# A change to a kernel

A Trainium2 kernel in raw Bass. Each change is traced through the code before it is run; then its result is given, and at the end why.

## The inputs

From the reference program:

~~~python
D_MODEL = 1024
BATCH = 1
SEQ = 128
DEPTH = 1
DEC_BATCH = 1
DEC_SEQ = 2048
PAST_LEN = 256
GRID_W = 64
MIX_POOL = D_MODEL // 2
POOL_WINDOWS = (2, 4, 8, 16)
N_POOL_GROUPS = len(POOL_WINDOWS)
POOL_GROUP_CH = MIX_POOL // N_POOL_GROUPS
SSD_INNER = D_MODEL - MIX_POOL
SSD_HEAD_DIM = 64
SSD_HEADS = SSD_INNER // SSD_HEAD_DIM
SSD_GROUPS = 2
SSD_STATE = 128
CONV_K = 5
CHUNK = 128
CONV_DIM = SSD_INNER + 2 * SSD_GROUPS * SSD_STATE
D_IN_PROJ = MIX_POOL + SSD_INNER + CONV_DIM + 2 * SSD_HEADS
N_EXPERTS = 16
EXPERT_FF = D_MODEL
CAPACITY_FACTOR = 2
N_MOD = 6
POS_BASE = 10000.0
EPS = 1e-6
kernel_name = 'hybrid_pool_ssd_ec_diffusion_step'
~~~

The reference program's inputs, by name, type and shape:

~~~text
x_prompt: float32 [1, 128, 1024]
x_sample: float32 [1, 2048, 1024]
state_ssm_fwd: float32 [1, 1, 8, 64, 128]
state_ssm_bwd: float32 [1, 1, 8, 64, 128]
c: float32 [1, 1024]
c_ctx: float32 [1024]
norm_mix_g: float32 [1, 1024]
w_ada: float32 [1, 1024, 6144]
b_ada: float32 [1, 6144]
w_in: float32 [1, 1024, 2064]
pool_w: float32 [1, 4, 128, 128]
pool_scale: float32 [1, 512]
conv_w: float32 [1, 5, 1024]
conv_b: float32 [1, 1024]
a_log_fwd: float32 [1, 8]
a_log_bwd: float32 [1, 8]
dt_bias_fwd: float32 [1, 8]
dt_bias_bwd: float32 [1, 8]
d_skip: float32 [1, 8]
ssm_norm_g: float32 [1, 512]
w_out: float32 [1, 1024, 1024]
norm_ffn_g: float32 [1, 1024]
w_router: float32 [1, 1024, 16]
w_gate: float32 [1, 16, 1024, 1024]
w_up: float32 [1, 16, 1024, 1024]
w_down: float32 [1, 16, 1024, 1024]
final_norm_g: float32 [1024]
~~~

## The kernel

This version passes the check below. Parts that the changes do not touch are left out, as marked.

~~~python
from contextlib import ExitStack
import numpy as np
import concourse.bass as bass
from concourse import mybir
F32 = mybir.dt.float32
F32R = mybir.dt.float32r
BF16 = mybir.dt.bfloat16
I32 = mybir.dt.int32
U32 = mybir.dt.uint32
ALU = mybir.AluOpType
ACT = mybir.ActivationFunctionType
AX_X = mybir.AxisListType.X
# ... lines 13 to 17 left out
NT = T // P
# ... lines 19 to 32 left out
C_LAT, C_CTX, G_MIX, G_FFN, G_FIN, G_SSM, S_POOL, B_CONV, W_CONV = 0, 8, 16, 24, 32, 40, 44, 48, 56
# ... lines 34 to 36 left out
SH_A, SC_A, G_A, SH_M, SC_M, G_M = (n * KD for n in range(6))
# ... lines 38 to 40 left out
def over_tiles(eng, count, tasks, lead=2):
# ... lines 42 to 44 left out
    def step(t, b, j):
# ... lines 46 to 52 left out
    for t in range(lo):
        step(t, t % 2, t // 2)
    if hi > lo:
        with eng.Fori(lo // 2, hi // 2) as j:
            step(j * 2, 0, j)
            step(j * 2 + 1, 1, j)
    for t in range(hi, count + lag_most):
        if hi > lo or t >= lo:
            step(t, t % 2, t // 2)
# ... lines 62 to 69 left out
        self.eng, self.sem = eng, sem
# ... lines 71 to 88 left out
class Kit:
# ... lines 90 to 96 left out
    def sem(self, name):
        Kit.used.append(self.dma_sem(name))
# ... lines 99 to 111 left out
NB, NB_FIRST = 12, 4
STRIP = 32
CHUNK_TILES = (3, 3, 3, 4, 4)
CHUNK_LAST = tuple(sum(CHUNK_TILES[:m + 1]) - 1 for m in range(5))
CHUNKS = [(P * (CHUNK_LAST[m] + 1 - n), P * n) for m, n in enumerate(CHUNK_TILES)]
NM = len(CHUNKS)
def pieces(t0, n):
    if t0 < CTX:
        return [(0, CTX - t0, U_CTX + t0), (CTX - t0, n - (CTX - t0), U_LAT)]
    return [(0, n, U_LAT + t0 - CTX)]
# ... lines 122 to 127 left out
Z_AT = 10
def column_of(kind, n):
    return {"dt": 2048, "conv": 1024 + P * n, "z": 512 + P * n, "pool": P * n}[kind]
def slot_of(kind, n):
    return {"conv": 8 + n, "z": 4 + n, "pool": n}[kind]
def early_group(m, q):
    return NM * 0 + 4 * m + q
def steady_group(j, m):
    return 4 * NM + NM * j + m
def bank_of(s):
    return 5 + s % 3 if s < 4 * NM else (5, 6, 7, 0)[(s - 4 * NM) % 4]
# ... lines 139 to 143 left out
def early_order():
    events, turned = [], 2
    for m in range(NM):
        while turned < NT and turned <= CHUNK_LAST[m] + 1:
            events.append(("turn", turned))
            turned += 1
        for q in range(4):
            events.append(("product", m, q))
            if q == 2:
                events.append(("dt_turn", m))
            if m + 1 < NM and turned < NT and turned <= CHUNK_LAST[m + 1] + 1:
                events.append(("turn", turned))
                turned += 1
    return events
def front(nc, g, io):
    with ExitStack() as ctx:
# ... lines 160 to 169 left out
        for buf in range(3):
            if buf == 2:
                whalf = shared("whalf", [P, KD // 2, 512])
            whi.append(k.sb(f"whi{buf}", [P, KD, P], F32R))
            wraw.append(shared(f"wraw{buf}", [P, KD, P]))
            wlo.append(k.sb(f"wlo{buf}", [P, KD, P], F32R))
# ... lines 176 to 211 left out
        macro_done, u_done, dt_turned, dt_copied = sems("macro_done", "u_done", "dt_turned", "dt_copied")
        z_stored = k.dma_sem("z_stored")
        pads_zero, conv_chain, conv_done, silu_done = sems("pads_zero", "conv_chain", "conv_done", "silu_done")
        acc_stored, u_stored = k.dma_sems("acc_stored", 2), k.dma_sems("u_stored", 2)
# ... lines 216 to 220 left out
        late_stored = k.dma_sem("late_stored")
        w_in = io["w_in"][0].rearrange("(k p) n -> p k n", p=P)
        w_ada = io["w_ada"][0].rearrange("(k p) n -> p k n", p=P)
        mixed = io["mixed"]
# ... lines 225 to 248 left out
        def _(sp):
# ... lines 250 to 281 left out
            def load_half():
                nonlocal half
# ... lines 284 to 287 left out
                else:
                    sp.wait_ge(macro_done, 4 * NM)
# ... lines 290 to 292 left out
            for j, (kind, n) in enumerate(STEADY):
                if j < 2:
                    sp.wait_ge(macro_done, early_group(NM - 1, 1 + j) + 1)
                else:
                    sp.wait_ge(macro_done, steady_group(j - 1, 0))
                load_w(w_buffer(j), column_of(kind, n))
# ... lines 299 to 303 left out
                    load_half()
                    load_half()
            while half < NHALF:
                load_half()
            sp.wait_ge(z_stored, 16 * (NM + 1))
            sp.wait_ge(pmm_done, 20)
            sp.dma_start(acc[:, 0, U_CTX:U_CTX + CTX], mixed[4, :, 0:CTX]).then_inc(z_back, 16)
            sp.dma_start(acc[:, 0, U_LAT:U_END], mixed[4, :, CTX:T]).then_inc(z_back, 16)
        @block.gpsimd
        def _(pool):
            pool.memset(g.ident[:, :], 0.0).then_inc(ones_made, 1)
            pool.memset(g.ones[:, :], 1.0).then_inc(ones_made, 1)
            pool.memset(ones_row[:, :], 1.0).then_inc(ones_made, 1)
            pool.memset(g.eps[:, :], EPS).then_inc(ones_made, 1)
            pool.memset(scond[:, :, :], 0.0).then_inc(ones_made, 1)
            pool.wait_ge(ones_made, 5)
            pool.affine_select(out=g.ident[:, :], in_=g.ident[:, :], compare_op=ALU.not_equal, fill=1.0,
                               base=0, pattern=[[-1, P]], channel_multiplier=1).then_inc(consts_made, 1)
            pool.affine_select(out=g.tri_le[:, :], in_=g.ones[:, :], compare_op=ALU.is_ge, fill=0.0,
                               base=0, pattern=[[1, P]], channel_multiplier=-1).then_inc(consts_made, 1)
            pool.affine_select(out=g.tri_ge[:, :], in_=g.ones[:, :], compare_op=ALU.is_ge, fill=0.0,
                               base=0, pattern=[[-1, P]], channel_multiplier=1).then_inc(consts_made, 1)
            for b in range(2):
                for lo, hi in ((0, U_CTX), (U_CTX + CTX, U_LAT), (U_END, UW)):
                    pool.memset(u[:, b, lo:hi], 0.0).then_inc(pads_zero, 1)
            def store_x(i):
                if i == 0:
                    pool.wait_ge(x_loaded[0], 16)
                else:
                    pool.wait_ge(pos_added, i)
                pool.dma_start(io["resid"][P * i:P * i + P, :], xin[:, i % 2, :]).then_inc(xs_stored[i % 2], 16)
            def store_z(m):
                pool.wait_ge(u_done, early_group(m, 3) + 1)
                t0, n = CHUNKS[m]
                at = 0
                for n1 in ((CTX, n - CTX) if m == 0 else (n,)):
                    pool.dma_start(mixed[4, :, t0 + at:t0 + at + n1], zst[:, at:at + n1]).then_inc(z_stored, 16)
                    at += n1
# ... lines 342 to 348 stand in the diff
            def store(kind, n, b, src, sem, ready):
                s, v = ready
                pool.wait_ge(s, v)
                slot = slot_of(kind, n)
                pool.dma_start(mixed[slot, :, 0:CTX], src[:, b, U_CTX:U_CTX + CTX]).then_inc(sem, 16)
                pool.dma_start(mixed[slot, :, CTX:T], src[:, b, U_LAT:U_END]).then_inc(sem, 16)
            for t in range(8):
                store("conv", t, t % 2, acc, acc_stored[t % 2], (silu_done, t + 1))
            for p in range(3):
                store("pool", p, p % 2, u, u_stored[p % 2], (pool_evac, 5 * (p + 1)))
            store("z", 1, 0, u, u_stored[0], (u_done, steady_group(Z_AT, NM)))
# ... lines 360 to 373 stand in the diff
                b = i % 2
                pe.wait_ge(xn_done, i + 1)
                if i == 1:
                    pe.wait_ge(cols_copied, 3)
                if i >= 2:
                    pe.wait_ge(ht_act, i - 1)
                    pe.wait_ge(ht_dve, i - 1)
                for kk in range(KD):
                    ins = pe.transpose(ps_t[b][:, kk, :], xn[:, b, P * kk:P * kk + P], g.ident[:, :])
                ins.then_inc(xt_done, 1)
            def group(s, m, buf):
                t0, n = CHUNKS[m]
                r = bank_before(s)
                if r is not None:
                    pe.wait_ge(u_done, r + 1)
                out = bank_of(s)
                if buf is None:
                    for kk in range(KD):
                        for q, h in enumerate((hhi, hlo)):
                            mm = pe.matmul(ps[0:2 * HH, out, 0:n], dtw[:, kk, :], h[:, kk, t0:t0 + n],
                                           start=(kk == 0 and q == 0), stop=(kk == KD - 1 and q == 1))
                else:
                    for kk in range(KD):
                        for q, (wt, h) in enumerate(((whi, hhi), (whi, hlo), (wlo, hhi))):
                            mm = pe.matmul(ps[:, out, 0:n], wt[buf][:, kk, :], h[:, kk, t0:t0 + n],
                                           start=(kk == 0 and q == 0), stop=(kk == KD - 1 and q == 2))
                mm.then_inc(macro_done, 1)
            def dt_turn(m):
                pe.wait_ge(sel_made, 2)
                pe.wait_ge(u_done, early_group(m, 0) + 1)
                for q in range(CHUNK_TILES[m]):
                    i = CHUNKS[m][0] // P + q
                    mm = pe.matmul(ps_dt[:, HH * i:HH * i + HH], zst[0:2 * HH, P * q:P * q + P], sel_dt[:, :],
                                   start=True, stop=True)
                mm.then_inc(dt_turned, 1)
            def pool_products(p):
                pe.wait_ge(p_done, p + 1)
                for m, (n, uo) in enumerate(POOL_CHUNKS):
# ... lines 412 to 414 left out
                    pe.matmul(ps[:, 1 + x % 2, 0:n], poolw[:, p, :], acc[:, P_IN[p], uo:uo + n],
# ... lines 416 to 453 left out
            for what, *at in order:
                if what == "turn":
                    turn(at[0])
                elif what == "dt_turn":
                    dt_turn(at[0])
                else:
                    m, q = at
                    if q == 0:
                        pe.wait_ge(lo_done, CHUNK_LAST[m] + 1)
# ... lines 463 to 466 left out
                    group(early_group(m, q), m, q - 1 if q else None)
            h = 0
            for j, (kind, n) in enumerate(STEADY):
                pe.wait_ge(wlo_done[w_buffer(j)], w_count(j))
                for m in range(NM):
                    group(steady_group(j, m), m, w_buffer(j))
# ... lines 473 to 482 left out
        def _(act):
# ... lines 484 to 493 left out
            def spread(i):
                b = i % 2
                act.wait_ge(x_loaded[b], 16 * (i // 2) + 16)
                if i:
                    act.wait_ge(pos_added, i)
                if i >= 2:
                    act.wait_ge(xt_done, i - 1)
                    act.wait_ge(rstd_done, i - 1)
                act.activation(xn[:, b, :], xin[:, b, :], ACT.Square, accum_out=stat[:, b, 0:1]).then_inc(ssq_done, 1)
                act.wait_ge(ssq_done, i + 1)
                act.activation(stat[:, b, 1:2], stat[:, b, 0:1], ACT.Sqrt, bias=g.eps[:, 0:1], scale=1.0 / D
                               ).then_inc(std_done, 1)
            def split_x(i):
                b, v = i % 2, 0 if i == 0 else 1
                cols = slice(P * i, P * i + P)
                act.wait_ge(xt_done, i + 1)
                if i == 0:
                    act.wait_ge(mod_chain, 3)
                for kk in range(4):
                    ins = act.activation(ht[:, kk, cols], ps_t[b][:, kk, :], ACT.Identity,
                                         scale=g.scale_a[:, kk, v:v + 1], bias=g.mod[:, SH_A + kk, v:v + 1])
                ins.then_inc(ht_act, 1)
                act.wait_ge(ht_act, i + 1)
                act.wait_ge(ht_dve, i + 1)
                act.activation(hhi[:, :, cols], ht[:, :, cols], ACT.Copy).then_inc(hi_done, 1)
            def split_w(buf, nth):
                act.wait_ge(w_loaded[buf], 16 * nth)
                act.activation(whi[buf][:, :, :], wraw[buf][:, :, :], ACT.Copy).then_inc(whi_done[buf], 1)
            def copy_out(s, m, dst_u, func=ACT.Copy):
                act.wait_ge(macro_done, s + 1)
                for po, pn, uo in pieces(*CHUNKS[m]):
                    ins = act.activation(dst_u[:, uo:uo + pn], ps[:, bank_of(s), po:po + pn], func)
                ins.then_inc(u_done, 1)
            def early_out(m, q):
                s, n = early_group(m, q), CHUNKS[m][1]
                if q == 0:
                    if m:
                        act.wait_ge(z_stored, 16 * (m + 1))
                    act.wait_ge(macro_done, s + 1)
                    act.activation(zst[0:2 * HH, 0:n], ps[0:2 * HH, bank_of(s), 0:n], ACT.Copy).then_inc(u_done, 1)
                elif q == 3:
                    act.wait_ge(dt_turned, m + 1)
                    act.wait_ge(macro_done, s + 1)
                    act.activation(zst[:, 0:n], ps[:, bank_of(s), 0:n], ACT.Copy).then_inc(u_done, 1)
                else:
                    if m == 0:
                        act.wait_ge(pads_zero, 6)
                    copy_out(s, m, u[:, q - 1, :])
            spread(0)
# ... lines 543 to 572 stand in the diff
                act.wait_ge(conv_done, t + 1)
                act.activation(acc[:, t % 2, U_CTX:U_END], acc[:, t % 2, U_CTX:U_END], ACT.Silu).then_inc(silu_done, 1)
            def pool_out(p):
                for m, (n, uo) in enumerate(POOL_CHUNKS):
                    x = 5 * p + m
                    act.wait_ge(pmm_done, x + 1)
                    act.activation(u[:, p % 2, uo:uo + n], ps[:, 1 + x % 2, 0:n], ACT.Copy,
                                   scale=g.cols[:, S_POOL + p:S_POOL + p + 1]).then_inc(pool_evac, 1)
            def row_out(n):
                act.wait_ge(half_done, 2 * n + 2)
                if n:
                    act.wait_ge(row_turned, n)
# ... lines 585 to 604 stand in the diff
                    act.wait_ge(conv_done, 7 + n)
                elif kind == "pool":
                    act.wait_ge(u_stored[n % 2], 32)
                else:
                    act.wait_ge(u_stored[(n + 1) % 2], 64 + 32 * (n // 3))
                for m in range(NM):
                    copy_out(steady_group(j, m), m, u[:, j % 2, :], ACT.Silu if kind == "z" else ACT.Copy)
                    if m == 3 and 1 <= j <= NB - NB_FIRST:
                        row_out(j - 1)
                if kind == "conv":
                    conv_silu(n - 1)
                if kind == "z" and n == 2:
                    act.wait_ge(z_back, 32)
                    act.activation(acc[:, 0, U_CTX:U_END], acc[:, 0, U_CTX:U_END], ACT.Silu).then_inc(z_silu, 1)
        @block.vector
        def _(dve):
            dve.wait_ge(consts_made, 1)
            dve.tensor_reduce(sel, g.ident[:, :].rearrange("p (s w) -> p w s", w=STRIP)[:, 0:2, :], AX_X, ALU.add
                              ).then_inc(sel_made, 1)
            dve.tensor_tensor(sel_dt[:, :], g.ident[0:2 * HH, 0:HH], g.ident[0:2 * HH, HH:2 * HH], ALU.add).then_inc(sel_made, 1)
            dve.wait_ge(pcol_loaded, 32)
            def place(i):
                b = i % 2
                if i == 0:
                    return
                dve.wait_ge(x_loaded[b], 16 * (i // 2) + 16)
                dve.wait_ge(pos_loaded[b], 32 * ((i + 1) // 2))
                dve.tensor_tensor(xin[:, b, 0:512], xin[:, b, 0:512], prow[:, b, :], ALU.add)
                dve.tensor_tensor(xin[:, b, 512:D], xin[:, b, 512:D], pcol[:, :], ALU.add).then_inc(pos_added, 1)
            def scale(i):
                b = i % 2
                dve.wait_ge(std_done, i + 1)
                dve.reciprocal(stat[:, b, 2:3], stat[:, b, 1:2]).then_inc(rstd_done, 1)
                dve.wait_ge(rstd_done, i + 1)
                dve.tensor_scalar(xn[:, b, :], xin[:, b, :], stat[:, b, 2:3], None, ALU.mult).then_inc(xn_done, 1)
            def modulate(i):
                b, v = i % 2, 0 if i == 0 else 1
                cols = slice(P * i, P * i + P)
                dve.wait_ge(xt_done, i + 1)
                for kk in range(4, KD):
                    ins = dve.tensor_scalar(ht[:, kk, cols], ps_t[b][:, kk, :], g.scale_a[:, kk, v:v + 1],
                                            g.mod[:, SH_A + kk, v:v + 1], ALU.mult, ALU.add)
                ins.then_inc(ht_dve, 1)
            def low(i):
                cols = slice(P * i, P * i + P)
                dve.wait_ge(hi_done, i + 1)
                dve.tensor_tensor(hlo[:, :, cols], ht[:, :, cols], hhi[:, :, cols].bitcast(F32), ALU.subtract
                                  ).then_inc(lo_done, 1)
            def split_w(buf, nth):
                dve.wait_ge(whi_done[buf], nth)
                dve.tensor_tensor(wlo[buf][:, :, :], wraw[buf][:, :, :], whi[buf][:, :, :].bitcast(F32),
                                  ALU.subtract).then_inc(wlo_done[buf], 1)
            place(0)
            scale(0)
            place(1)
            scale(1)
# ... lines 661 to 666 stand in the diff
                              bada[:, 0:4 * NB_FIRST].rearrange("p (n m) -> p n m", n=NB_FIRST).unsqueeze(3)
                              .broadcast_to([P, NB_FIRST, 4, 2]), ALU.add).then_inc(mod_chain, 1)
            dve.wait_ge(mod_chain, 1)
            gains = g.cols[:, G_MIX:G_MIX + 8].unsqueeze(2).broadcast_to([P, KD, 2])
            dve.tensor_tensor(g.scale_a[:, :, :], g.mod[:, SC_A:SC_A + 8, :], gains, ALU.mult).then_inc(mod_chain, 1)
# ... lines 672 to 678 stand in the diff
                low(i - 2)
                if i < NT:
                    scale(i)
                if 4 <= i < 7:
                    split_w(i - 4, 1)
            chain = Chain(dve, conv_chain)
            def conv(t):
                b = t % 2
                chain.start(t)
                dve.wait_ge(u_done, early_group(NM - 1, 1 + t) + 1 if t < 2 else steady_group(t - 2, NM))
                if t == 0:
                    dve.wait_ge(xt_done, NT)
                    for n in range(2):
                        dve.wait_ge(xs_stored[n], 16 * ((NT + 1 - n) // 2))
                if t >= 2:
                    dve.wait_ge(acc_stored[b], 32 * (t // 2))
                out = acc[:, b, U_CTX:U_END]
                chain.link(dve.tensor_scalar(out, u[:, b, U_CTX - 2:U_END - 2], g.cols[:, W_CONV + t:W_CONV + t + 1],
                                             g.cols[:, B_CONV + t:B_CONV + t + 1], ALU.mult, ALU.add))
                for q in range(1, 5):
                    at = W_CONV + 8 * q + t
                    ins = dve.scalar_tensor_tensor(out, u[:, b, U_CTX + q - 2:U_END + q - 2], g.cols[:, at:at + 1], out,
                                                   ALU.mult, ALU.add)
                    if q < 4:
                        chain.link(ins)
                ins.then_inc(conv_done, 1)
                chain.end(t)
            def pooling(p):
                b, win = p % 2, WINDOWS[p]
                def link(ins):
                    pool_links[0] += 1
                    ins.then_inc(pool_chain, 1)
                    dve.wait_ge(pool_chain, pool_links[0])
                dve.wait_ge(u_done, steady_group(POOL_AT + p, NM))
                if p == 0:
                    dve.wait_ge(acc_stored[0], 128)
                    dve.wait_ge(acc_stored[1], 128)
# ... lines 716 to 719 left out
                while 2 * half < win:
# ... lines 721 to 737 left out
            def add_mod(n):
                dve.wait_ge(row_turned, n + 1)
                at = 4 * (NB_FIRST + n)
                dve.tensor_tensor(g.mod[:, at:at + 4, :], ps_mod[:, :, :],
                                  bada[:, at:at + 4].unsqueeze(2).broadcast_to([P, 4, 2]), ALU.add).then_inc(mod_added, 1)
            pool_links = [0]
            split_w(0, 2)
            conv(0)
            split_w(1, 2)
            conv(1)
            for j, (kind, n) in enumerate(STEADY):
                if 1 <= j < NS_COL - 1:
                    split_w(w_buffer(j + 1), w_count(j + 1))
                if 0 <= j - 2 < NB - NB_FIRST:
                    add_mod(j - 2)
                if kind == "conv":
                    conv(n)
                elif kind == "pool":
# ... lines 756 to 768 left out
def decays(nc, g, io):
    with ExitStack() as ctx:
# ... lines 771 to 796 left out
        def _(act):
# ... lines 798 to 800 left out
            act.activation(e[:, :, :], mag[:, :, :], ACT.Exp, scale=-1.0).then_inc(exp_done, 1)
            for n, (_, dst) in enumerate(rows):
# ... lines 803 to 811 left out
        def _(pe):
            for n, (col, _) in enumerate(rows):
# ... lines 814 to 861 left out
def back_states(nc, g, io):
    N = NT - 2
    with ExitStack() as ctx:
# ... lines 865 to 880 left out
        mixed = io["mixed"]
        block = ctx.enter_context(nc.Block())
        @block.gpsimd
        def _(pool):
            pool.wait_ge(settled, 1)
            def store(n, b, j):
                if first_tiles(n, 1):
                    pool.wait_ge(st_copied, 2)
                else:
                    hold(pool, settled, (h_done, n))
                pool.dma_start(io["back"][bass.ds(n, 1), :, :].rearrange("o p c -> (o p) c"), hb[:, b, :]
                               ).then_inc(hb_stored[b], 16)
            over_tiles(pool, N + 1, [(store, 0)])
# ... lines 894 to 896 left out
        def _(sp):
            sp.nop().then_inc(settled, 1)
            for d, name in enumerate(("state_ssm_fwd", "state_ssm_bwd")):
                sp.dma_start(st[:, d, :, :], io[name][0, 0].rearrange("(a h) d n -> (h d) a n", a=4)).then_inc(st_loaded, 16)
            def load(n, b, j):
                if not first_tiles(n, 2):
                    hold(sp, settled, (turned, n - 1))
                sp.dma_start(xb[:, b, :, :], mixed[8:14, :, bass.ds(n * -P + 16 * P, P)].rearrange("s p t -> p s t")
# ... lines 905 to 969 left out
def mixer(nc, g, io):
    with ExitStack() as ctx:
# ... lines 972 to 976 left out
        xt, zt = k.sb("xt", [P, 512]), k.sb("zt", [P, 2, 512])
        xe = k.sb("xe", [P, 2, 512])
        xk = k.sb("xk", [P, 512])
        bt, cbt = k.sb("bt2", [P, 256]), k.sb("cbt", [P, 256])
        ex = k.sb("ex", [P, 4, 512])
        y, y2 = k.sb("y", [P, 512]), k.sb("y2", [P, 512])
        y3, hd = k.sb("y3", [P, 512]), k.sb("hd", [P, 512])
        yn = k.sb("yn", [P, 512])
        mhi, mlo = k.sb("mhi", [P, KD, P], F32R), k.sb("mlo", [P, KD, P], F32R)
        wohi, wolo = k.sb("wohi", [P, KD, D], F32R), k.sb("wolo", [P, KD, D], F32R)
        stg = k.sb("stg", [P, 2, D])
        wr = k.sb("wr", [P, KD, NE])
        o = k.sb("o", [P, D])
        xr, xn = k.sb("xr", [P, 2, D]), k.sb("xn2", [P, 2, D])
        h2t = k.sb("h2t", [P, KD, P])
        sy, sx = k.sb("sy", [P, 8]), k.sb("sx", [P, 8])
        sto = k.sb("sto", [P, 2, 512])
        b0, b1, b2 = k.ps("b0", [P, 512]), k.ps("b1", [P, 512]), k.ps("b2", [P, 512])
        b34 = k.ps("b34", [P, 2, 512])
        b5 = k.ps("b5", [P, 512])
        b67 = k.ps("b67", [P, 2, 512])
        S = {}
        for name in ("settled3", "wr_loaded", "wo_hi", "wo_lo", "tb_done", "turned2", "cb_done", "xt_done2", "zt_done",
                     "bt_done2", "cbt_done", "quad_done", "exp_done2", "xd_done", "xk_done", "m_sum", "m_done", "ymm_done",
                     "s_done2", "hf_done", "hd_done", "x_turned", "diag_done", "comb_chain", "comb_done", "yssq", "yln", "yr0", "ynewt", "yn_done",
                     "yt_done", "yt_copied", "mhi_done", "mlo_done", "o_done", "res_chain", "resid_done", "xssq", "xln",
                     "xr0", "xnewt", "xn_done2", "xt2_done", "h2_act", "h2_dve", "r_done", "logits_done",
                     "zero_made", "so_mm", "so_copied", "so_turned", "so_out", "out_stored"):
            S[name] = k.sem(name)
        hb_loaded = k.sems("hb_loaded", 2)
        mt_loaded, xs_loaded = k.sems("mt_loaded", 2), k.sems("xs_loaded", 2)
        wo_loaded = k.sems("wo_loaded", 2)
        xr_stored, xn_stored = k.dma_sems("xr_stored", 2), k.dma_sems("xn_stored", 2)
        so_stored = k.dma_sem("so_stored")
        w_out = io["w_out"][0].rearrange("(k p) n -> p k n", p=P)
        mixed = io["mixed"]
        block = ctx.enter_context(nc.Block())
# ... lines 1014 to 1019 stand in the diff
                    hold(sp, S["settled3"], (S["mlo_done"], i - 1), (S["ymm_done"], i - 1), (S["resid_done"], i - 1))
                sp.dma_start(mt[:, b, :, :], mixed[:, :, tile_cols(i)].rearrange("s p t -> p s t")).then_inc(mt_loaded[b], 16)
                sp.dma_start(xs[:, b, :], io["resid"][tile_cols(i), :]).then_inc(xs_loaded[b], 16)
                if not first_tiles(i, 1):
                    sp.dma_start(hb[:, b, :], io["back"][bass.ds(i * -1 + 16, 1), :, :].rearrange("o p c -> (o p) c")
                                 ).then_inc(hb_loaded[b], 16)
            def load_w(i, b, j):
                if first_tiles(i, 1):
                    for kk in range(KD):
                        if kk >= 2:
                            sp.wait_ge(S["wo_lo"], kk - 1)
                        sp.dma_start(stg[:, kk % 2, :], w_out[:, kk, :]).then_inc(wo_loaded[kk % 2], 16)
            over_tiles(sp, NT, [(load, 0), (load_w, 1)])
        @block.gpsimd
        def _(pool):
            pool.wait_ge(S["settled3"], 1)
            pool.memset(g.hf[:, 0, :], 0.0).then_inc(S["zero_made"], 1)
            def skip(i, b, j):
                pool.wait_ge(S["xt_done2"], i + 1)
                if not first_tiles(i, 1):
                    pool.wait_ge(S["comb_done"], i)
                dsk = per_head(g.rows[:, R_DSKIP:R_DSKIP + H])
                pool.tensor_tensor(heads(xk[:, :]), heads(xt[:, :]), dsk, ALU.mult).then_inc(S["xk_done"], 1)
            def store(i, b, j):
                hold(pool, S["settled3"], (S["resid_done"], i + 1))
                pool.dma_start(io["x2"][tile_cols(i), :], xr[:, b, :]).then_inc(xr_stored[b], 16)
                hold(pool, S["settled3"], (S["xn_done2"], i + 1))
                pool.dma_start(io["normed"][tile_cols(i), :], xn[:, b, :]).then_inc(xn_stored[b], 16)
                if first_tiles(i, 1):
                    pool.wait_ge(S["so_out"], 2)
                    for d, name in enumerate(("new_fwd", "new_bwd")):
                        pool.dma_start(io[name][0, 0].rearrange("(a h) d n -> (h d) a n", a=4),
                                       sto[:, d, :].rearrange("p (a n) -> p a n", a=4)).then_inc(so_stored, 16)
            over_tiles(pool, NT, [(skip, 0), (store, 1)])
            pool.wait_ge(so_stored, 32)
            for s in (xr_stored, xn_stored):
                pool.wait_ge(s[0], 16 * ((NT + 1) // 2))
                pool.wait_ge(s[1], 16 * (NT // 2))
        @block.tensor
        def _(pe):
# ... lines 1060 to 1096 left out
            def scan(i, b, j):
# ... lines 1098 to 1127 left out
                if first_tiles(i, 1):
# ... lines 1129 to 1133 left out
                    for d, src in enumerate((y2, o)):
# ... lines 1135 to 1142 left out
            def project(i, b, j):
# ... lines 1144 to 1150 left out
                for half in range(2):
                    for kk in range(KD):
                        for q, (a, w) in enumerate(((mhi, wohi), (mhi, wolo), (mlo, wohi))):
# ... lines 1154 to 1173 left out
        def _(act):
# ... lines 1175 to 1180 left out
            def copies(i, b, j):
# ... lines 1182 to 1184 left out
                for half, src in enumerate((g.da_hi, g.da_lo)):
# ... lines 1186 to 1219 left out
            def root(i, s, n, ready, ssq, lnd, r0):
                act.wait_ge(S[ssq], i + 1)
                act.activation(s[:, 1:2], s[:, 0:1], ACT.Ln, bias=g.eps[:, 0:1], scale=1.0 / n).then_inc(S[lnd], 1)
                act.wait_ge(S[lnd], i + 1)
                act.activation(s[:, 2:3], s[:, 1:2], ACT.Exp, scale=-0.5).then_inc(S[r0], 1)
# ... lines 1225 to 1232 left out
            def high(i, b, j):
                act.wait_ge(S["yt_done"], i + 1)
                for a in range(4):
                    ins = act.activation(mt[:, b, 4 + a, :], b5[:, P * a:P * a + P], ACT.Copy,
                                         scale=g.cols[:, G_SSM + a:G_SSM + a + 1])
# ... lines 1238 to 1246 left out
            def modulate(i, b, j):
                w = 0 if first_tiles(i, 1) else 1
                act.wait_ge(S["xt2_done"], i + 1)
                if not first_tiles(i, 1):
                    act.wait_ge(S["r_done"], i)
                for kk in range(4):
                    ins = act.activation(h2t[:, kk, :], b67[:, 0, P * kk:P * kk + P], ACT.Identity,
                                         scale=g.scale_m[:, kk, w:w + 1], bias=g.mod[:, SH_M + kk, w:w + 1])
                ins.then_inc(S["h2_act"], 1)
# ... lines 1256 to 1258 left out
            over_tiles(act, NT, [(copies, 0), (first_exps, 0), (modulate, 2), (y_root, 1), (last_exps, 0), (high, 1),
                                 (logits_out, 2), (copy_x, 0), (more_copies, 0), (high_w, 0), (x_root, 1)])
        @block.vector
        def _(dve):
# ... lines 1263 to 1329 left out
            def modulate(i, b, j):
                w = 0 if first_tiles(i, 1) else 1
                dve.wait_ge(S["xt2_done"], i + 1)
                if not first_tiles(i, 1):
                    dve.wait_ge(S["r_done"], i)
                for kk in range(4, KD):
                    ins = dve.tensor_scalar(h2t[:, kk, :], b67[:, 1, P * (kk - 4):P * (kk - 4) + P],
                                            g.scale_m[:, kk, w:w + 1], g.mod[:, SH_M + kk, w:w + 1], ALU.mult, ALU.add)
                ins.then_inc(S["h2_dve"], 1)
# ... lines 1339 to 1343 left out
            def low(i, b, j):
                dve.wait_ge(S["mhi_done"], i + 1)
                dve.tensor_tensor(mlo[:, :, :], mt[:, b, 0:KD, :], mhi[:, :, :].bitcast(F32), ALU.subtract
                                  ).then_inc(S["mlo_done"], 1)
# ... lines 1348 to 1365 left out
            over_tiles(dve, NT, [(low, 1), (weigh_x, 0), (mask_products, 0), (low_w, 0), (decay_state, 0),
                                 (residual, 1), (combine_first, 0), (scale_x, 1), (combine, 0), (modulate, 1), (scale_y, 0)])
NV = 5
BITS = 30
STEP = 2
# ... lines 1371 to 1374 left out
def selection(nc, g, io):
    assert CAP_C == 16
    with ExitStack() as ctx:
# ... lines 1378 to 1478 left out
        def _(dve):
# ... lines 1480 to 1518 left out
            for n in range(NROUND):
                low = BITS - STEP * (n + 1)
# ... lines 1521 to 1531 left out
                link(dve.tensor_scalar(inc[:, :], digit[:, :], float(1 << low), None, ALU.mult))
# ... lines 1533 to 1561 left out
def experts(nc, g, io):
    with ExitStack() as ctx:
# ... lines 1564 to 1620 left out
        def _(pool):
            pool.wait_ge(settled, 1)
            def gather(e):
                waits = [(idx_done, e + 1)]
                if not first_tiles(e, 1):
                    waits.append((xin_done, e * 8))
# ... lines 1627 to 1631 left out
            def scatter(e, a):
                waits = [(yo_done, e * 6 + (2 * a + 2))]
                if not first_tiles(e, 1):
                    waits.append((added, e * 48))
# ... lines 1636 to 1652 left out
        def _(pe):
# ... lines 1654 to 1683 left out
            def product(dst, c, m, rhi, rlo, hidden_from=None):
                cols = slice(P * m, P * m + P)
                for kk in range(KD):
                    if hidden_from is not None:
                        pe.wait_ge(hlo_done, hidden_from + (kk + 1))
                    for q, (w, r) in enumerate(((whi, rhi), (whi, rlo), (wlo, rhi))):
# ... lines 1690 to 1693 left out
            def body(e, first, left):
                pe.wait_ge(xlo_done, e + 1)
                for ft in range(KD):
                    for kind in range(2):
                        c = 2 * (ft // 2) + kind
                        bank = (2 * ft + kind) % 4
                        if ft < 2:
                            if not first:
                                pe.wait_ge(yt_done, e * 8 + (2 * ft + kind - 3))
                        else:
                            pe.wait_ge((silu_done, hid_done)[kind], e * 8 + (ft - 1))
# ... lines 1705 to 1738 left out
        def _(act):
# ... lines 1740 to 1746 left out
            def rows_in(e, kk):
                act.wait_ge(xin_done, e * 8 + (kk + 1))
                act.activation(xf[:, kk, 0:CAP_L], ps_x[:, 0, 0:CAP_L], ACT.Identity,
                               scale=g.scale_m[:, kk, 1:2], bias=g.mod[:, SH_M + kk, 1:2])
                act.activation(xf[:, kk, CAP_L:ROWS], ps_x[:, 0, CAP_L:ROWS], ACT.Identity,
                               scale=g.scale_m[:, kk, 0:1], bias=g.mod[:, SH_M + kk, 0:1]).then_inc(xf_act, 1)
# ... lines 1753 to 1894 left out
def final(nc, g, io):
    with ExitStack() as ctx:
# ... lines 1897 to 1915 left out
        def _(pool):
            pool.wait_ge(settled, 1)
            def store(i, b, j):
                hold(pool, settled, (out_done, i + 1))
                dst = io["y_prompt"][0] if first_tiles(i, 1) else io["y_sample"][0][tile_cols(i - 1), :]
                pool.dma_start(dst, xo[:, b, :]).then_inc(stored[b], 16)
            over_tiles(pool, NT, [(store, 0)])
# ... lines 1923 to 1931 left out
        def _(act):
            act.wait_ge(row_done, 1)
            act.activation(fg[:, :], ps_row[:, :], ACT.Copy).then_inc(fg_done, 1)
            def spread(i, b, j):
                act.wait_ge(x_loaded[b], 16 * j + 16)
                if not first_tiles(i, 2):
                    act.wait_ge(rstd_done, i - 1)
                act.activation(junk[:, :], xi[:, b, :], ACT.Square, accum_out=st[:, b, 0:1]).then_inc(ssq_done, 1)
                act.wait_ge(ssq_done, i + 1)
                act.activation(st[:, b, 1:2], st[:, b, 0:1], ACT.Sqrt, bias=g.eps[:, 0:1], scale=1.0 / D).then_inc(std_done, 1)
            over_tiles(act, NT, [(spread, 0)])
        @block.vector
        def _(dve):
            dve.wait_ge(fg_done, 1)
            def scale(i, b, j):
                dve.wait_ge(std_done, i + 1)
                dve.reciprocal(st[:, b, 2:3], st[:, b, 1:2]).then_inc(rstd_done, 1)
                dve.wait_ge(rstd_done, i + 1)
                if not first_tiles(i, 2):
                    dve.wait_ge(stored[b], 16 * j)
                dve.scalar_tensor_tensor(xo[:, b, :], xi[:, b, :], st[:, b, 2:3], fg[:, :], ALU.mult, ALU.mult
                                         ).then_inc(out_done, 1)
            over_tiles(dve, NT, [(scale, 0)])
# ... lines 1955 to 1996 left out
def shape_constants():
# ... lines 1998 to 2002 left out
    for gi, w in enumerate(WINDOWS):
# ... lines 2004 to 2008 left out
def kernel(**inputs):
# ... lines 2010 to 2013 left out
    for name, a in list(inputs.items()) + list(shape_constants().items()):
        a = np.ascontiguousarray(a)
        arrays[f"in_{name}"] = a
        io[name] = nc.dram_tensor(f"in_{name}", a.shape, mybir.dt.from_np(a.dtype), kind="ExternalInput").ap()
    for name, shape in (("mixed", (MIXC, P, T)), ("resid", (T, D)), ("normed", (T, D)),
                        ("x2", (T, D)), ("back", (NT - 1, P, 512))):
        io[name] = nc.dram_tensor(name, shape, F32, kind="Internal").ap()
    outs = ("y_prompt", "y_sample", "new_fwd", "new_bwd")
    for name, (shape, _) in zip(outs, _OUTS):
        io[name] = nc.dram_tensor(f"out_{name}", shape, F32, kind="ExternalOutput").ap()
# ... lines 2024 to 2026 left out
~~~

## The check

Each version is built for the chip and then run in the instruction-level simulator with its race detector on. The run must end, and the outputs must be finite and agree with the reference within bounds. A version can fail by a data race, a semaphore race, a deadlock, NaN or inf, wrong values, a read of memory that it has not written, or a refusal by the build. The simulator fills memory that was never written with NaN and refuses most reads of bytes that still belong to an earlier tile.

## Change 1, to the kernel above

~~~diff
--- before.py
+++ after.py
@@ -342,7 +342,7 @@
             stored_z = 0
             for i in range(NT):
                 store_x(i)
-                if stored_z + 1 < NM and i == CHUNK_LAST[stored_z + 1]:
+                if stored_z + 1 < NM and i == min(CHUNK_LAST[stored_z + 1] + 1, NT - 1):
                     store_z(stored_z)
                     stored_z += 1
             store_z(NM - 1)
@@ -360,14 +360,15 @@
             store("pool", 3, 1, u, u_stored[1], (pool_evac, 20))
             store("z", 2, 1, u, u_stored[1], (u_done, steady_group(Z_AT + 1, NM)))
             store("z", 0, 0, acc, late_stored, (z_silu, 1))
-            store("z", 3, 0, u, u_stored[0], (u_done, steady_group(Z_AT + 2, NM)))
+            for m, (t0, n) in enumerate(CHUNKS):
+                pool.wait_ge(u_done, steady_group(Z_AT + 2, m) + 1)
+                for po, pn, uo in pieces(t0, n):
+                    pool.dma_start(mixed[slot_of("z", 3), :, t0 + po:t0 + po + pn], u[:, 0, uo:uo + pn]).then_inc(u_stored[0], 16)
             for b in range(2):
                 pool.wait_ge(xs_stored[b], 16 * ((NT + 1 - b) // 2))
                 pool.wait_ge(acc_stored[b], 32 * 4)
-            pool.wait_ge(z_stored, 16 * (NM + 1))
-            pool.wait_ge(u_stored[0], 32 * 4)
-            pool.wait_ge(u_stored[1], 32 * 3)
-            pool.wait_ge(late_stored, 32)
+            g.mixed_stored = [(z_stored, 16 * (NM + 1)), (u_stored[0], 32 * 3 + 16 * (NM + 1)), (u_stored[1], 32 * 3),
+                              (late_stored, 32)]
         @block.tensor
         def _(pe):
             def turn(i):
@@ -543,30 +544,31 @@
             spread(1)
             act.wait_ge(dtw_loaded, 16)
             act.activation(dtw[:, :, 0:HH], dtraw[:, :, HH:2 * HH], ACT.Copy).then_inc(whi_done[3], 1)
+            spread(2)
+            spread(3)
             for n in range(NB_FIRST):
                 act.wait_ge(block_done, n + 1)
                 act.activation(mod_row[:, n, :], ps[:, 4 + n, :], ACT.Copy).then_inc(block_copied, 1)
-            step, waiting = 2, []
-            def steps(upto):
-                nonlocal step
-                while step <= min(upto, NT + 1):
-                    split_x(step - 2)
-                    if step < NT:
-                        spread(step)
-                    if 4 <= step < 7:
-                        split_w(step - 4, 1)
-                    step += 1
+            waiting = []
+            split_x(0)
+            split_x(1)
             for what, *at in order:
                 if what == "turn":
-                    steps(at[0] + 1)
+                    i = at[0]
+                    for group in waiting:
+                        early_out(*group)
+                    waiting = []
+                    split_x(i)
+                    if i + 2 < NT:
+                        spread(i + 2)
+                    if i < 5:
+                        split_w(i - 2, 1)
                 elif what == "product":
-                    m, q = at
-                    if q == 0:
-                        steps(CHUNK_LAST[m] + 2)
-                    if waiting:
-                        early_out(*waiting.pop())
-                    waiting.append((m, q))
-            early_out(*waiting.pop())
+                    waiting.append(at)
+            for group in waiting:
+                if group == [NM - 1, 3]:
+                    split_w(0, 2)
+                early_out(*group)
             act.wait_ge(dt_turned, NM)
             act.activation(g.dt_raw[:, :, :].rearrange("p i h -> p (i h)"), ps_dt, ACT.Copy).then_inc(dt_copied, 1)
             def conv_silu(t):
@@ -585,20 +587,19 @@
                 else:
                     act.wait_ge(z_stored, 16 * (NM + 1))
                 act.activation(zst[:, :], ps_block, ACT.Copy).then_inc(row_copied, 1)
-            split_w(0, 2)
             for j, (kind, n) in enumerate(STEADY):
+                if kind == "pool" and n >= 2:
+                    pool_out(n - 2)
+                if kind == "z" and n == 1:
+                    pool_out(2)
+                if kind == "z" and n == 2:
+                    pool_out(3)
                 if j + 1 < NS_COL:
                     split_w(w_buffer(j + 1), w_count(j + 1))
                 if kind == "conv" and j == 0:
                     conv_silu(0)
                 if kind == "pool" and n == 0:
                     conv_silu(7)
-                if kind == "pool" and n >= 2:
-                    pool_out(n - 2)
-                if kind == "z" and n == 1:
-                    pool_out(2)
-                if kind == "z" and n == 2:
-                    pool_out(3)
                 if kind == "conv":
                     act.wait_ge(conv_done, n - 1)
                 elif kind == "pool" and n < 2:
@@ -661,6 +662,9 @@
             dve.wait_ge(whi_done[3], 1)
             dve.tensor_tensor(dtw[:, :, HH:2 * HH], dtraw[:, :, HH:2 * HH], dtw[:, :, 0:HH].bitcast(F32),
                               ALU.subtract).then_inc(wlo_done[3], 1)
+            for i in (2, 3):
+                place(i)
+                scale(i)
             dve.wait_ge(mod_turned, 1)
             dve.tensor_tensor(g.mod[:, 0:4 * NB_FIRST, :].rearrange("p (n m) w -> p n m w", n=NB_FIRST),
                               ps[:, 4:8, 0:8].rearrange("p n (m w) -> p n m w", w=2),
@@ -672,7 +676,10 @@
             dve.wait_ge(mod_chain, 2)
             dve.tensor_tensor(g.scale_a[:, :, :], g.scale_a[:, :, :], gains, ALU.add).then_inc(mod_chain, 1)
             dve.wait_ge(mod_chain, 3)
-            for i in range(2, NT + 2):
+            for i in range(2):
+                modulate(i)
+                low(i)
+            for i in range(4, NT + 2):
                 modulate(i - 2)
                 if i < NT:
                     place(i)
@@ -1014,6 +1021,8 @@
         @block.sync
         def _(sp):
             sp.nop().then_inc(S["settled3"], 1)
+            for sem, value in g.mixed_stored:
+                sp.wait_ge(sem, value)
             sp.dma_start(wr[:, :, :], io["w_router"][0].rearrange("(k p) e -> p k e", p=P)).then_inc(S["wr_loaded"], 16)
             def load(i, b, j):
                 if not first_tiles(i, 2):
~~~

### Trace

1. Hunks in order.
 - GpSimd: `store_z(m)` moves one tile later, to `min(CHUNK_LAST[..] + 1, NT - 1)` (`zst`, `z_stored`).
 - GpSimd: z3 is stored per chunk from `u[:, 0]` on `u_stored[0]`. Four final waits go into `g.mixed_stored`.
 - ScalarE: `spread(2)` and `spread(3)` precede the block copies. The early loop is rewritten, and `split_w(0, 2)` moves before `early_out(4, 3)`.
 - ScalarE steady loop: `pool_out` precedes `split_w(j+1)`.
 - VectorE: `place`/`scale` of 2 and 3 precede the `mod_turned` wait, and the tile loop starts at 4.
 - Mixer sync: waits over `g.mixed_stored` before its loads.

2. Event list. `CHUNK_LAST` is (2, 5, 8, 12, 16). The order is turn 2, turn 3, p(0,0), turn 4, p(0,1), turn 5, p(0,2), dt 0, turn 6, p(0,3), p(1,0), turn 7, p(1,1), turn 8, p(1,2), dt 1, turn 9, p(1,3), p(2,0), turn 10, and so on. The tail is p(3,2), dt 3, turn 16, p(3,3), p(4,0) to p(4,3). Starred unpacking makes `at` a list, so `group == [NM - 1, 3]` matches once, at the end.

3. Can the store shift deadlock GpSimd? `store_z(0)` follows `store_x(6)` and needs u_done 4, from `early_out(0,3)`, which ScalarE reaches at turn 7. Turn 6 first needs `spread(8)`. Tile 8 reuses the slot of tile 6, whose store is already issued. At turn 7 `early_out(0,3)` gives u_done 4, two DMAs bring `z_stored` to 32, and `early_out(1,0)` asks for 16*2 = 32. `store_z(1)` follows `store_x(9)`; turn 9 spreads tile 11, which needs only store 9. `store_z(2)` follows `store_x(13)`; `early_out(2,3)` is flushed at turn 13, and `early_out(3,0)` at turn 14 then finds 64. `store_z(3)` comes at i = 16, after `store_x(16)`, and `early_out(4,0)` gets its 80. No cycle here.

4. PE against the ScalarE flushes. `group(s)` in the early part needs the group three earlier copied. s = 4 needs u_done 2 (flushed at turn 5), s = 5 needs 3 (turn 6), and s = 16 needs 14, group (3,1), flushed at turn 15. `dt_turn(1)` needs group (1,0), flushed at turn 7. `turn(i)` needs `ht_act` i - 1, which is `split_x(i-2)`, and `xn_done` i + 1, from VectorE's `scale(i)` after `spread(i)`, which from i = 4 on runs at turn i - 2. p(1,0) waits `lo_done` 6: `split_x(5)` ran at turn 5, and VectorE's i = 7 runs `low(5)` before `scale(7)`. The last, p(4,0), needs 17: `split_x(16)` at turn 16, `low(16)` at i = 18. These chains all advance.

5. VectorE counts. `place(2)` makes pos_added 2, as `spread(2)` expects; `scale(2)` waits std_done 3 and only then comes `place(3)`, giving 3 for `spread(3)`. `modulate` and `low` run for 0 and 1, then i = 4 takes tile 2. `split_w(0..2, 1)` at i = 4, 5, 6 pairs with ScalarE at turns 2, 3, 4. Each tile is handled once.

6. Does `spread(2)` before the block copies block? It waits `xt_done` 1, and `spread(3)` waits `xt_done` 2. If PE issued turns 0 and 1 only after something needing `block_copied`, that would be a cycle. Those PE lines are left out. `turn(1)` waits `cols_copied` 3, whose producer is also unseen. The printed lines do not show a cycle. Overwriting `xn` is guarded by the same `xt_done` wait, and `stat` by `rstd_done`.

7. `split_w(0, 2)` waits `w_loaded[0]` 32. That load follows macro_done 18, group (4,1), the last reader of buffer 0. Even if sync first waited macro_done 20, PE's s = 19 needs only u_done 17, already produced by `early_out(4,0)`. Closed by `sp.wait_ge(macro_done, early_group(NM - 1, 1 + j) + 1)`.

8. `pool_out` before `split_w`. With `POOL_AT` apparently 6, pool n = 2 is j = 8, and `pool_out(0)` needs products fed by `pooling(0)`. If VectorE pools in its own iteration 6, that needs `split_w(7)`, done in ScalarE iteration 6. Likewise `pool_out(1)` at j = 9 needs iteration 7, `pool_out(2)` at 10 needs 8, and `pool_out(3)` at 11 needs 9. `add_mod(7)` in iteration 9 needs `row_out(7)` from ScalarE iteration 8. The body of the pooling branch is unseen, but even one iteration of delay would be harmless. The writes to `u` keep their `pmm_done` guard.

9. Chunked z3 store: Z_AT + 2 is j = 12, and `steady_group(12, m) + 1` is exactly that copy's count. For m = 0 two pieces are issued and only the later copy increments; ScalarE's queue is strict FIFO, so both are written. Destinations `t0 + po` cover 0 to T. DMAs number 6, so `u_stored[0]` ends at 96 + 96 = 192, the listed `32 * 3 + 16 * (NM + 1)`. Nothing in front rewrites `u[:, 0]` afterwards.

10. Removed waits. GpSimd's section no longer ends with waits for the stores to `mixed` slots 0 to 7. `back_states` reads `mixed[8:14]`, the conv slots, and the kept `acc_stored` waits cover those. The mixer reads all slots, after `sp.wait_ge(sem, value)` on the same queue that issues its loads. The DRAM side is closed.

11. The SBUF side: can `decays` or `back_states` write bytes that the z0 store (`acc[:, 0]`) or z3 store (`u[:, 0]`) still reads? The Trainium skill says a DMA's data is known complete only at its full semaphore count. A clash needs those phases' buffers to overlap `u` or `acc`; the allocation lines are left out. Front holds much more than a small phase would, so overlap is not implied. The mixer's larger buffers are filled largely downstream of sync's loads, hence after the waits.

12. Semaphore lifetime: the four are made with `k.dma_sem(s)`, unlike `k.sem`, which also records itself in `Kit.used`. Whether a DMA semaphore survives the phase is in unseen lines; the printed split suggests separate treatment, but does not prove it.

13. Weighing. Every traced count agrees and no cycle appears in the printed queues. The riskiest new access is the front-to-mixer handover of `u[:, 0]` and `acc[:, 0]`; for `mixed` it is closed by `sp.wait_ge(sem, value)`, while SBUF reuse stays open and, if unordered, would show as a data race. Second is the early `spread(2)`, which could hang through hidden PE order. The forecast is a pass, with moderate confidence.

Verdict before the run: it passes the check (chance of passing: 62 in 100).

### Result

The version passed the check. It also gave the right result on a Trainium2 chip.

## Why change 1 passed

A near version deadlocked:

~~~text
DeadlockException: Deadlock detected!
simulate(): machine quiescent with 5 timeline(s) still parked — deadlock:
  Core 0: SP waits for PL, PL waits for ACT, ACT waits for SP.
  The program has branches, so an instruction said to be still to come may never run.
  Core 0: SP is stuck at I-110 (EventSemaphore, just before kernel.py:260): front_xs_stored0 (Sem120) is 48 and must be >= 64. PL I-253 (DMACopy, kernel.py:334) would add 16, but comes 2 instructions after I-250, where PL is stuck; 5 more instructions would add to it.
[cut]
~~~

From that version to this one:

~~~diff
--- before.py
+++ after.py
@@ -343,5 +343,5 @@
             for i in range(NT):
                 store_x(i)
-                if stored_z + 1 < NM and i == CHUNK_LAST[stored_z + 1]:
+                if stored_z + 1 < NM and i == min(CHUNK_LAST[stored_z + 1] + 1, NT - 1):
                     store_z(stored_z)
                     stored_z += 1
~~~

The riskiest place is the trigger for `store_z(0)`. The rewritten ScalarE loop runs `early_out` only at the next "turn" event, so group (0,3), whose copy brings `u_done` to 4, is copied at turn 7. Turn 6 comes before it and runs `spread(8)`, which waits for tile 8 to be loaded into slot 0. That load may start only once tile 6 has been stored from the slot.

In the near version `store_z(0)` ran at `i == CHUNK_LAST[1]`, that is 5, ahead of `store_x(6)`. Its message fits: `front_xs_stored0` is 48 (tiles 0, 2 and 4) and must reach 64, and the adding DMACopy lies behind the point where PL is stuck. That point is likely `pool.wait_ge(u_done, early_group(m, 3) + 1)`; the message does not name the semaphore. SP waits for PL, PL for ACT, and ACT, likely in `spread(8)`, for SP.

Here `min(CHUNK_LAST[stored_z + 1] + 1, NT - 1)` gives 6, so `store_x(6)` is issued first. The later triggers are 9, 13 and 16. The cap is needed because `CHUNK_LAST[4] + 1` is 17, which `range(NT)` never reaches.

The deciding rule comes from the code and the message: a wait on an in-order queue must not stand ahead of the store that its own producer needs.

The trace in hindsight. Step 3 decided it: it places `store_z(0)` after `store_x(6)`, `spread(8)` at turn 6 and `early_out(0,3)` at turn 7, which is exactly the order the near version lacks. Step 6 rested on left-out PE lines, step 8 on an assumed `POOL_AT` and an unseen pooling branch, step 11 on a guess about where buffers lie, and step 12 on unseen kit code. The pass settles all four for the simulator: no hang, no race reported on `u[:, 0]` or `acc[:, 0]`, and the handed-over semaphores work. On the chip only a right result is known; it does not prove that later phases never reuse bytes of a store in flight.

To carry over. When copies on one engine are deferred to a later event, list what that engine must first wait for, and check that the store queue issues those stores before any wait on the deferred copies; check the last trigger against the loop's bound too.
